# A change to a kernel

A Trainium2 kernel in raw Bass. Each change is traced through the code before it is run; then its result is given, and at the end why.

## The inputs

From the reference program:

~~~python
D_MODEL = 1024
BATCH = 1
SEQ = 2048
DEPTH = 1
CHUNK = 64
MIX_WIDTH = D_MODEL
ATTN_WIDTH = MIX_WIDTH // 2
SGU_WIDTH = MIX_WIDTH - ATTN_WIDTH
HEAD_DIM = 64
N_HEADS = ATTN_WIDTH // HEAD_DIM
KV_HEADS = 2
GQA_GROUP = N_HEADS // KV_HEADS
WINDOW = 128
WINDOW_CHUNKS = WINDOW // CHUNK
ROPE_THETA = 10000.0
SGU_BLOCK = 128
SGU_GROUPS = 4
SGU_GROUP_DIM = SGU_WIDTH // SGU_GROUPS
Q_DIM = N_HEADS * HEAD_DIM
KV_DIM = KV_HEADS * HEAD_DIM
IN_DIM = Q_DIM + 2 * KV_DIM + 2 * SGU_WIDTH
D_FF = int(math.ceil((8 * D_MODEL / 3) / 256) * 256)
NORM_EPS = 1e-6
NEG_INF = -1e30
kernel_name = "hymba_swa_sink_gmlp_sandwich_block"
_drawn_inputs = setup_inputs
def setup_inputs(seed: int = 0) -> dict:
    key = jax.random.key(seed)
    ks = jax.random.split(key, 18)
    f32 = jnp.float32
    def gain(k, n):
        return 1.0 + 0.05 * jax.random.normal(k, (DEPTH, n), f32)
    return {
        "x": jax.random.normal(ks[0], (BATCH, SEQ, D_MODEL), f32),
        "norm_mix_pre": gain(ks[1], D_MODEL),
        "norm_mix_post": gain(ks[2], D_MODEL),
        "w_in": jax.random.normal(ks[3], (DEPTH, D_MODEL, IN_DIM), f32) * D_MODEL ** -0.5,
        "attn_sinks": 0.5 * jax.random.normal(ks[4], (DEPTH, N_HEADS), f32),
        "sgu_ln_g": gain(ks[5], SGU_WIDTH),
        "sgu_ln_b": 0.02 * jax.random.normal(ks[6], (DEPTH, SGU_WIDTH), f32),
        "sgu_w": jax.random.normal(ks[7], (DEPTH, SGU_GROUPS, SGU_BLOCK, SGU_BLOCK), f32) * SGU_BLOCK ** -0.5,
        "sgu_b": 1.0 + 0.1 * jax.random.normal(ks[8], (DEPTH, SGU_GROUPS, SGU_BLOCK), f32),
        "norm_out_attn": gain(ks[9], ATTN_WIDTH),
        "norm_out_sgu": gain(ks[10], SGU_WIDTH),
        "w_out": jax.random.normal(ks[11], (DEPTH, MIX_WIDTH, D_MODEL), f32) * MIX_WIDTH ** -0.5,
        "norm_ffn_pre": gain(ks[12], D_MODEL),
        "norm_ffn_post": gain(ks[13], D_MODEL),
        "w_gate": jax.random.normal(ks[14], (DEPTH, D_MODEL, D_FF), f32) * D_MODEL ** -0.5,
        "w_up": jax.random.normal(ks[15], (DEPTH, D_MODEL, D_FF), f32) * D_MODEL ** -0.5,
        "w_down": jax.random.normal(ks[16], (DEPTH, D_FF, D_MODEL), f32) * D_FF ** -0.5,
    }
def setup_inputs(seed=0):
    import zlib
    import numpy as np
    out = dict(_drawn_inputs(seed))
    spreads = {}
    factors = {'attn_sinks': 8.0, 'sgu_ln_g': 3.015, 'sgu_ln_b': 7.019}
    for name, (base, spread) in spreads.items():
        noise = np.random.default_rng([zlib.crc32(name.encode()), seed]).standard_normal(out[name].shape)
        drawn = base * np.exp(spread * noise) if base else spread * noise
        out[name] = __import__('jax').numpy.asarray(drawn.astype(out[name].dtype))
    for name, factor in factors.items():
        out[name] = (out[name] * factor).astype(out[name].dtype)
    return out
~~~

## The kernel

This version passes the check below. Parts that the changes do not touch are left out, as marked.

~~~python
import numpy as np
import concourse.bass as bass
from concourse import mybir
F32 = mybir.dt.float32
F32R = mybir.dt.float32r
BF16 = mybir.dt.bfloat16
ALU = mybir.AluOpType
ACT = mybir.ActivationFunctionType
AX_X = mybir.AxisListType.X
P = 128
SEQ, D = 2048, 1024
KD = D // P
TILES = SEQ // P
# ... lines 14 to 23 left out
NB = SEQ // BLK
# ... lines 25 to 27 left out
NG = DFF // GW
# ... lines 29 to 38 left out
def build_kernel(nc, x, x_t, w_in, w_out, w_gu, w_dn, gain_in, gain_out, post_mix, pre_ffn,
                 post_ffn, sinks, ln_g, ln_b, sgu_wt, sgu_bt, rope, out):
    mix_d = nc.dram_tensor("mix_d", (SEQ, D), F32).ap()
    x1_d = nc.dram_tensor("x1_d", (SEQ, D), F32).ap()
# ... lines 43 to 46 left out
    def at(name, kb, shape, dt=F32):
        return nc.alloc_sbuf_tensor_at(name, [P] + list(shape), dt, offset=START + int(kb * KB))
# ... lines 49 to 85 left out
    xres = [at(f"xres{i}", 56 + 4 * i, [D]) for i in range(2)]
# ... lines 87 to 90 left out
    h2n = at("h2n", 116, [D])
    squares2 = at("squares2", 200, [D], BF16)
    s_at = [0, 16, 64, 120, 136, 152, 168]
    s_raw = [at(f"s_raw{i}", kb + 8, [BP, Q]) for i, kb in enumerate(s_at)]
    s_hi = [at(f"s_hi{i}", kb, [BP, Q], F32R) for i, kb in enumerate(s_at)]
    s_lo = [at(f"s_lo{i}", kb + 8, [BP, Q], F32R) for i, kb in enumerate(s_at)]
    t_at = [80, 32]
    t_raw = [at(f"t_raw{u}", kb, [8, Q]) for u, kb in enumerate(t_at)]
    t_lo = [at(f"t_lo{u}", kb, [8, Q], F32R) for u, kb in enumerate(t_at)]
    t_hi = [at(f"t_hi{u}", kb + 16, [7, Q], F32R) for u, kb in enumerate(t_at)]
    th = [at(f"th{i}", 184 + 2 * i, [512]) for i in range(2)]
# ... lines 102 to 107 stand in the diff
    tb_hi = [at(f"tb_hi{i}", kb, [NG, 512], F32R) for i, kb in enumerate(tb_hi_at)]
    tb_lo = [at(f"tb_lo{i}", kb, [NG, 512], F32R) for i, kb in enumerate(tb_lo_at)]
    sb_raw = [at(f"sb_raw{i}", kb, [NG, P]) for i, kb in enumerate((102, 131))]
    sb_hi = [at(f"sb_hi{i}", kb, [NG, P], F32R) for i, kb in enumerate((66, 120))]
    sb_lo = [at(f"sb_lo{i}", kb + 5.5, [NG, P], F32R) for i, kb in enumerate((66, 120))]
    y = at("y", 144, [TILES, D])
    postf = at("postf", 208, [D])
    squares3 = at("squares3", 212, [D], BF16)
    x1r = [at(f"x1r{i}", 112 + 4 * i, [D]) for i in range(2)]
    place = [218.0]
    def small(name, *shape):
# ... lines 119 to 167 left out
    mix_in, xres_in, x1_out, h2_out = pair("mix_in"), pair("xres_in"), pair("x1_out"), sem("h2_out")
    mixT_full, mixT_hi_done, mixT_split, mm2_full = sem("mixT_full"), sem("mixT_hi_done"), sem("mixT_split"), sem("mm2_full")
    ssm_done, msm_ready, rstdm_ready = sem("ssm_done"), sem("msm_ready"), sem("rstdm_ready")
    y_done, x1_done, ssy_done, msy_ready = sem("y_done"), sem("x1_done"), sem("ssy_done"), sem("msy_ready")
    rstdy_ready, h2n_done, h2T_full = sem("rstdy_ready"), sem("h2n_done"), sem("h2T_full")
# ... lines 173 to 180 left out
    th_done, sil_done, act_done, act_sums, act_out = sem("th_done"), sem("sil_done"), sem("act_done"), sem("act_sums"), sem("act_out")
    tb_in, tb_sub_in = [sem(f"tb_in{i}") for i in range(4)], pair("tb_sub_in")
    tb_sum, tb_hi_done, tb_split = sem("tb_sum"), sem("tb_hi_done"), sem("tb_split")
# ... lines 184 to 189 left out
    def rows(t):
        return bass.ds(t * P, P)
# ... lines 192 to 199 left out
    def add_x1(e, f):
# ... lines 201 to 203 left out
        e.tensor_tensor(y[:, t, :], y[:, t, :], x1r[f % 2][:, :], ALU.add).then_inc(out_done, 1)
# ... lines 205 to 208 left out
    def over_tiles(e, body):
        body(0, 0, 0, 0, True)
        body(0, 1, 1, 0, True)
        with e.Fori(1, TILES // 2 - 1) as j:
# ... lines 213 to 216 left out
    def over_groups(e, body):
        for b in range(NB):
            body(b * NG, b, True, False)
            with e.Fori(1, NG - 1) as g:
# ... lines 221 to 228 left out
    with block:
        @block.sync
        def _(e):
# ... lines 232 to 243 left out
            for dst, src in ((cs[:, 1:TILES, :], rope[:, 1:TILES, :]), (sgu_w[:, :, :], sgu_wt)):
                e.dma_start(dst, src).then_inc(consts, 16)
            for dst, src in ((sgub, sgu_bt), (sinkb, sinks), (lng, ln_g), (lnb, ln_b), (gcol_out, gain_out)):
                e.dma_start(dst[:, :], src).then_inc(consts, 16)
# ... lines 248 to 250 left out
            def tile(k, par, more, ahead=True):
                if more:
                    e.wait_ge(ssx_done, k + 3)
                    e.dma_start(xt[par][:, :], x[rows(k + 4), :]).then_inc(x_in[par], 16)
# ... lines 255 to 259 left out
                e.dma_start(mix_d[rows(k), :], mix[par][:, :]).then_inc(mix_out[par], 16)
            with e.Fori(0, TILES // 2 - 2) as j:
# ... lines 262 to 273 left out
            for p in range(2):
                e.wait_ge(rot_done, 2 * TILES)
                e.wait_ge(t_full[1], use_q(TILES - 1) + 1)
                e.dma_start(xres[p][:, :], x[p * P:(p + 1) * P, :]).then_inc(xres_in[p], 16)
# ... lines 278 to 282 left out
            def load_mix(k, par):
                e.wait_ge(mixT_full, 2 * k - 2)
                e.dma_start(mixin[par][:, :], mix_d[rows(k), :]).then_inc(mix_in[par], 16)
            def h2_store(j):
                e.wait_ge(sums_done, 4 * j + 4)
                e.dma_start(h2_d[j // BP, :, j % BP, :, :], quarters[:, 1:8, :]).then_inc(h2_out, 16)
# ... lines 289 to 294 left out
            def act_store(g):
                e.wait_ge(act_sums, 4 * g + 4)
                e.dma_start(act_d[g // NG, :, :, :, g % NG, :].rearrange("p s t n -> p (s t) n"),
                            ac[:, 1:8, :].rearrange("p s (t n) -> p (s t) n", n=P)).then_inc(act_out, 16)
            def tile2(k):
                j, par = k // 2, k % 2
                if k + 3 < TILES:
                    load_mix(k + 3, 1 - par)
                if k == TILES - 1:
                    e.wait_ge(mm2_full, TILES)
# ... lines 305 to 314 stand in the diff
                    if k < TILES - 1:
                        e.wait_ge(h2n_done, k)
                        e.wait_ge(x1_out[1 - par], 16 * (j + par))
                        e.dma_start(xres[1 - par][:, :], x[rows(k + 1), :]).then_inc(xres_in[1 - par], 16)
            for k in range(TILES):
                tile2(k)
                if k == 0:
                    e.wait_ge(wout_split, KD)
                if k == 1:
                    for p in range(2):
                        e.wait_ge(mix_out[p], 16 * (TILES // 2))
                if k == 9:
                    load_t(0)
                    e.wait_ge(h2_out, 16 * BP)
# ... lines 329 to 331 left out
            for g in range(GROUPS):
# ... lines 333 to 340 left out
                if g == NG - 1:
                    e.wait_ge(h2_out, 8 * TILES)
# ... lines 343 to 345 left out
            half = [slice(0, 6), slice(6, NG)]
            def load_tb(i, kh, nh, c):
                e.dma_start(tb_raw[i % 2][:, half[c], :], w_dn[kh, nh, :, half[c], :]).then_inc(tb_in[i % 2 * 2 + c], 16)
            def load_sub(i, kh, nh, c):
                e.dma_start(tb_sub[i % 2][:, half[c], :], w_dn[kh, nh, :, half[c], :]).then_inc(tb_sub_in[c], 16)
# ... lines 351 to 356 left out
            def load_x1(f):
                if f >= 2:
                    e.wait_ge(out_done, f - 1)
                e.dma_start(x1r[f % 2][:, :], x1_d[rows(final_tile(f)), :]).then_inc(x1r_in[f % 2], 16)
            def store_out(f):
                t = final_tile(f)
                e.wait_ge(out_done, f + 1)
                e.dma_start(out[rows(t), :], y[:, t, :]).then_inc(out_stored, 16)
            e.wait_ge(prod_done, 7 * (2 * GROUPS - 1))
            load_tb(0, 0, 0, 0)
            load_tb(0, 0, 0, 1)
            load_sb(0)
            e.wait_ge(prod_done, 7 * (2 * GROUPS - 1) + 5)
            load_sb(1)
            e.wait_ge(prod_done, 14 * GROUPS)
            for it in range(7 * TILES // 2):
                i, m = it // (TILES // 2), it % (TILES // 2)
                if it + 2 == BP:
                    e.wait_ge(act_out, 16 * GROUPS)
                if it + 2 < 7 * TILES // 2:
                    load_sb(it + 2)
                if m == 0 and 0 < i < 6:
                    e.wait_ge(dn_done, TILES // 2 * i)
# ... lines 380 to 398 stand in the diff
                    load_sub(4, 0, 0, m)
                if i == 4 and m < 2:
                    load_tb(5, 1, 1, m)
                if i == 4 and m == 2:
                    for p in range(2):
                        e.wait_ge(x1_out[p], 8 * TILES)
                    load_x1(0)
                    load_x1(1)
                if i == 5 and m < 2:
                    load_tb(6, 1, 0, m)
# ... lines 409 to 418 left out
        def _(e):
# ... lines 420 to 432 left out
            def tile(j, par, before, last, ahead):
# ... lines 434 to 439 left out
                e.tensor_tensor(qrot[:, :].rearrange("p (i kv d) -> p kv i d", kv=KVH, d=HD),
                                ropeA[:, 0:AW].rearrange(qv, kv=KVH, d=HD),
                                ropeB[:, 0:AW].rearrange(qv, kv=KVH, d=HD), ALU.add).then_inc(rot_done, 1)
                e.tensor_tensor(krot[:, :], ropeA[:, AW:AW + P], ropeB[:, AW:AW + P],
                                ALU.add).then_inc(rot_done, 1)
# ... lines 445 to 460 left out
                e.tensor_tensor(vn[:, :], vn1[:, :], lnb[:, :], ALU.add).then_inc(vn_ready, 1)
# ... lines 462 to 466 left out
            def tile2(j, par, before, last, ahead):
                k = 2 * j + par
                e.wait_ge(msm_ready, k + 1)
                e.tensor_tensor(rstdm[:, par:par + 1], msm[:, par:par + 1], mhalf[:, 0:1],
                                ALU.pow).then_inc(rstdm_ready, 1)
                e.wait_ge(msy_ready, k + 1)
                e.tensor_tensor(rstdy[:, par:par + 1], msy[:, par:par + 1], mhalf[:, 0:1],
                                ALU.pow).then_inc(rstdy_ready, 1)
            def t_sums(n, u):
                t = t_raw[u]
                e.wait_ge(t_in[u], 8 * (n - u) + 16)
                e.tensor_tensor(t[:, R3, :], t[:, B22, :], t[:, B12, :], ALU.subtract).then_inc(tsum_done, 1)
                e.tensor_tensor(t[:, R1, :], t[:, B12, :], t[:, B11, :], ALU.subtract).then_inc(tsum_done, 1)
                e.wait_ge(tsum_done, 4 * n + 2)
                e.tensor_tensor(t[:, R2, :], t[:, B22, :], t[:, R1, :], ALU.subtract).then_inc(tsum_done, 1)
# ... lines 482 to 484 left out
                e.tensor_tensor(t[:, R4, :], t[:, B21, :], t[:, R2, :], ALU.subtract).then_inc(tsum_done, 1)
            def corner(n, g, u):
                e.wait_ge(pcopy_done, 2 * n + 2)
                e.wait_ge(u3_done, n + 1)
                if u:
                    e.wait_ge(sil_done, 4 * g + 1)
                elif not isinstance(g, int) or g:
                    e.wait_ge(act_done, 4 * g - 3)
                e.tensor_tensor(v22[:, :], u3[:, :], p5[:, :], ALU.add).then_inc(v22_done, 1)
            def group(g, b, first, last):
                for u in range(2):
                    if not (last and u and b + 1 == NB):
                        t_sums(2 * g + u + 1, 1 - u)
                    corner(2 * g + u, g, u)
            tile2(0, 0, 0, 0, True)
            tile2(0, 1, 1, 0, True)
            with e.Fori(1, TILES // 2 - 1) as j:
                for par in range(2):
                    tile2(j, par, 2, 0, True)
            t_sums(0, 0)
            tile2(TILES // 2 - 1, 0, 2, 0, False)
            tile2(TILES // 2 - 1, 1, 2, 1, False)
            e.wait_ge(ssy_done, TILES)
            over_groups(e, group)
            for f in range(TILES):
                e.wait_ge(msf_ready, f + 1)
                if f >= 2:
                    e.wait_ge(yf_done, f - 1)
                e.tensor_tensor(rstdf[:, f % 2:f % 2 + 1], msf[:, f % 2:f % 2 + 1], mhalf[:, 0:1],
                                ALU.pow).then_inc(rstdf_ready, 1)
                if f < TILES - 1:
                    add_x1(e, f)
        @block.scalar
        def _(e):
# ... lines 519 to 571 left out
            def wout_hi_parts(first, end):
                if first == 0:
# ... lines 574 to 577 left out
                for c in range(first, end):
# ... lines 579 to 595 left out
            def quarter_copies(k, j, odd, first=False):
                if not (odd or first):
                    e.wait_ge(h2_out, 16 * j)
                for i in range(2):
                    e.wait_ge(h2T_full, 2 * k + i + 1)
                    e.activation(quarters[:, (0, 3)[i] if odd else 1 + i, :], S[:, i, :], ACT.Copy)\
                        .then_inc(quarter_done, 1)
            def tile2(j, par, before, last, ahead):
                k = 2 * j + par
                if not last and before:
                    mix_hi(k + 1, 1 - par)
                e.wait_ge(mm2_full, k + 1)
                e.activation(squares2[:, :], flat(M[par][:, :, :]), ACT.Square,
                             accum_out=ssm[:, par:par + 1]).then_inc(ssm_done, 1)
                e.wait_ge(ssm_done, k + 1)
                e.activation(msm[:, par:par + 1], ssm[:, par:par + 1], ACT.Copy, scale=1.0 / D,
                             bias=EPS).then_inc(msm_ready, 1)
                if before:
                    quarter_copies(k - 1, j, par == 0, before == 1)
                e.wait_ge(x1_done, k + 1)
                e.activation(squares2[:, :], xres[par][:, :], ACT.Square,
                             accum_out=ssy[:, par:par + 1]).then_inc(ssy_done, 1)
                e.wait_ge(ssy_done, k + 1)
                e.activation(msy[:, par:par + 1], ssy[:, par:par + 1], ACT.Copy, scale=1.0 / D,
                             bias=EPS).then_inc(msy_ready, 1)
            def s_hi_part(b, i):
                e.wait_ge(s_in[i], 16 * b + 16)
                e.activation(s_hi[i][:, :, :], s_raw[i][:, :, :], ACT.Copy).then_inc(s_hi_done, 1)
            def t_hi_parts(n, u):
                e.wait_ge(t_in[u], 8 * (n - u) + 16)
                if not isinstance(n, int) or n >= 2:
                    e.wait_ge(prod_done, 7 * n - 8)
                e.activation(t_hi[u][:, 0:3, :], t_raw[u][:, 1:4, :], ACT.Copy).then_inc(t_hi_done, 1)
                e.wait_ge(tsum_done, 4 * n + 2)
                e.activation(t_hi[u][:, 3:5, :], t_raw[u][:, 4:6, :], ACT.Copy).then_inc(t_hi_done, 1)
                e.wait_ge(tsum_done, 4 * n + 4)
# ... lines 632 to 645 stand in the diff
                if not isinstance(n, int) or n:
                    e.wait_ge(u2_done, n)
                e.activation(p1[:, :], GU[u][0], ACT.Copy).then_inc(pcopy_done, 1)
                e.wait_ge(prod_done, 7 * n + 2)
                if not isinstance(n, int) or n:
                    e.wait_ge(v22_done, n)
                e.activation(p5[:, :], GU[u][1], ACT.Copy).then_inc(pcopy_done, 1)
            def tanh(i, src):
                e.activation(th[i][:, :], src, ACT.Tanh, scale=0.5).then_inc(th_done, 1)
            def group(g, b, first, last):
                n = 2 * g
# ... lines 657 to 672 stand in the diff
                    e.wait_ge(sil_done, 4 * g - 1)
                tanh(0, v22[:, :])
                e.wait_ge(prod_done, 7 * n + 5)
                if not (first and b == 0):
                    e.wait_ge(sil_done, 4 * g)
                tanh(1, GU[0][0])
                e.wait_ge(v12_done, n + 1)
                e.wait_ge(sil_done, 4 * g + 1)
                tanh(0, v12[:, :])
                e.wait_ge(v21_done, n + 1)
                e.wait_ge(sil_done, 4 * g + 2)
                tanh(1, v21[:, :])
                copies(n + 1, 1)
                if not (last and b + 1 == NB):
                    t_hi_parts(n + 2, 0)
                if last and b + 1 < NB:
                    for i in range(4):
                        s_hi_part(b + 1, i)
            over_groups(e, group)
            half = [slice(0, 6), slice(6, NG)]
            def tb_hi_part(i, c):
                e.activation(tb_hi[i % 2][:, half[c], :], tb_raw[i % 2][:, half[c], :], ACT.Copy).then_inc(tb_hi_done, 1)
# ... lines 695 to 706 left out
                e.activation(msf[:, c], ssf[:, c], ACT.Copy, scale=1.0 / D, bias=EPS).then_inc(msf_ready, 1)
            for c in range(2):
                e.wait_ge(tb_in[c], 16)
                if c == 0:
                    e.wait_ge(prod_done, 7 * (2 * GROUPS - 1) + 2)
                tb_hi_part(0, c)
            e.wait_ge(prod_done, 7 * (2 * GROUPS - 1) + 3)
            sb_hi_part(0)
            for it in range(7 * TILES // 2):
                i, m = it // (TILES // 2), it % (TILES // 2)
                if it == 0:
# ... lines 718 to 727 stand in the diff
                        e.wait_ge(dn_done, TILES // 2 * i)
                    tb_hi_part(i + 1, c)
                if i == 5:
                    squares(m)
                if i == 6 and m:
                    squares(m + 7)
            squares(TILES - 1)
        @block.vector
        def _(e):
            def h_lo(m, par):
                e.wait_ge(h_hi_done, m + 1)
                e.tensor_tensor(hT_lo[par][:, :], hT_raw[par][:, :], hT_hi[par][:, :].bitcast(F32),
                                ALU.subtract).then_inc(h_split, 1)
# ... lines 741 to 757 left out
            def tile(j, par, before, last, ahead):
# ... lines 759 to 772 left out
                if not before:
                    e.wait_ge(consts, 16 * 7)
                    e.tensor_scalar(first_q, first_q, pbias[0:CH, 0:1], None, ALU.add).then_inc(masked, 1)
# ... lines 776 to 783 left out
                e.tensor_tensor(dsink[:, :], sinkb[:, :], mtop[:, :], ALU.subtract).then_inc(soft_ready, 1)
# ... lines 785 to 790 left out
                e.tensor_scalar(varm[:, :], mv[:, 1:2], EPS, None, ALU.add).then_inc(var_ready, 1)
# ... lines 792 to 794 left out
                e.tensor_scalar(vhat[:, :], gel[:, SW:2 * SW], mv[:, 0:1], rstdv[:, 0:1], ALU.subtract,
# ... lines 796 to 799 left out
                e.tensor_tensor(dtot[:, :], den[:, :], esink[:, :], ALU.add).then_inc(dtot_done, 1)
# ... lines 801 to 812 left out
                for g in range(SG):
                    ins = e.scalar_tensor_tensor(out=sB[:, chunk(g)], in0=S[:, 1, chunk(g)], scalar=sgub[:, g:g + 1],
                                                 in1=gel[:, chunk(g)], op0=ALU.add, op1=ALU.mult)
# ... lines 816 to 826 left out
            def wout_lo_parts(first, end):
                for c in range(first, end):
                    e.wait_ge(wout_hi_done, c + 1)
                    e.scalar_tensor_tensor(out=wout_lo[:, c, :], in0=wout_raw[c][:, :], scalar=gcol_out[:, c:c + 1],
                                           in1=wout_hi[:, c, :].bitcast(F32), op0=ALU.mult,
                                           op1=ALU.subtract).then_inc(wout_split, 1)
            def mix_lo(k, par):
                for i in range(2):
                    e.wait_ge(mixT_hi_done, 2 * k + i + 1)
                    half = slice(i * 512, (i + 1) * 512)
                    e.tensor_tensor(mixT_lo[par][:, half], T[i][:, :], mixT_hi[par][:, half].bitcast(F32),
                                    ALU.subtract).then_inc(mixT_split, 1)
            h_lo(0, 0)
            e.wait_ge(gains_in, 16)
            for i in range(len(PIECES)):
                c, w, raw, hi, lo = piece(i)
                e.wait_ge(win_hi_done, i + 1)
                e.scalar_tensor_tensor(out=lo, in0=raw, scalar=gcol_in[:, c:c + 1],
                                       in1=hi.bitcast(F32), op0=ALU.mult,
                                       op1=ALU.subtract).then_inc(win_split, 1)
# ... lines 847 to 852 left out
            def pair_sums(j):
                e.wait_ge(quarter_done, 4 * j + 4)
                q = quarters
                if not isinstance(j, int) or j:
                    e.wait_ge(h2_out, 16 * j)
                e.tensor_tensor(q[:, 4, :], q[:, 0, :], q[:, 3, :], ALU.add).then_inc(sums_done, 1)
                e.tensor_tensor(q[:, 6, :], q[:, 1, :], q[:, 0, :], ALU.subtract).then_inc(sums_done, 1)
                e.wait_ge(sums_done, 4 * j + 1)
                e.tensor_tensor(q[:, 5, :], q[:, 4, :], q[:, 1, :], ALU.subtract).then_inc(sums_done, 1)
                e.wait_ge(sums_done, 4 * j + 3)
                e.tensor_tensor(q[:, 7, :], q[:, 2, :], q[:, 5, :], ALU.subtract).then_inc(sums_done, 1)
            def tile2(j, par, before, last, ahead):
                k = 2 * j + par
                if not last and before:
                    mix_lo(k + 1, 1 - par)
                e.wait_ge(rstdm_ready, k + 1)
                e.scalar_tensor_tensor(out=ytmp[:, :], in0=flat(M[par][:, :, :]), scalar=rstdm[:, par:par + 1],
                                       in1=postm[:, :], op0=ALU.mult, op1=ALU.mult).then_inc(y_done, 1)
                e.wait_ge(xres_in[par], 16 * (j + 1))
                e.wait_ge(y_done, k + 1)
                e.tensor_tensor(xres[par][:, :], ytmp[:, :], xres[par][:, :], ALU.add).then_inc(x1_done, 1)
                if before:
                    if par == 0:
                        pair_sums(j - 1)
                    e.wait_ge(h2T_full, 2 * k)
                e.wait_ge(rstdy_ready, k + 1)
                e.scalar_tensor_tensor(out=h2n[:, :], in0=xres[par][:, :], scalar=rstdy[:, par:par + 1],
                                       in1=pref[:, :], op0=ALU.mult, op1=ALU.mult).then_inc(h2n_done, 1)
            def s_lo_part(b, i):
                e.wait_ge(s_hi_done, 7 * b + i + 1)
                e.tensor_tensor(s_lo[i][:, :, :], s_raw[i][:, :, :], s_hi[i][:, :, :].bitcast(F32),
                                ALU.subtract).then_inc(s_split, 1)
            def t_lo_parts(n, u):
                e.wait_ge(tsum_done, 4 * n + 4)
                for c, (first, end) in enumerate(((1, 4), (4, 6), (6, 8))):
                    e.wait_ge(t_hi_done, 3 * n + c + 1)
                    e.tensor_tensor(t_lo[u][:, first:end, :], t_raw[u][:, first:end, :],
# ... lines 890 to 903 stand in the diff
                e.wait_ge(pcopy_done, 2 * n + 1)
                e.tensor_tensor(u2[:, :], GU[u][2], p1[:, :], ALU.add).then_inc(u2_done, 1)
                e.wait_ge(prod_done, 7 * n + 4)
                e.wait_ge(u2_done, n + 1)
                if not isinstance(n, int) or n:
                    e.wait_ge(v22_done, n)
                e.tensor_tensor(u3[:, :], GU[u][3], u2[:, :], ALU.add).then_inc(u3_done, 1)
            def upper(n, u):
                e.wait_ge(prod_done, 7 * n + 6)
                e.tensor_tensor(v12[:, :], GU[u][1], u2[:, :], ALU.add).then_inc(v12_done, 1)
            def lower(n, u):
                e.wait_ge(prod_done, 7 * n + 7)
# ... lines 916 to 925 stand in the diff
                e.wait_ge(v22_done, 2 * g + 2)
                gated(3, v22[:, :])
                e.wait_ge(prod_done, 14 * g + 12)
                gated(1, GU[1][0])
            def upper_end(g):
                upper(2 * g + 1, 1)
                e.wait_ge(v12_done, 2 * g + 2)
                gated(2, v12[:, :])
            def gated_end(g):
                e.wait_ge(v21_done, 2 * g + 2)
                gated(0, v21[:, :])
                e.wait_ge(act_done, 4 * g + 4)
                e.tensor_tensor(ac[:, 4, :], ac[:, 0, :], ac[:, 3, :], ALU.add).then_inc(act_sums, 1)
                e.tensor_tensor(ac[:, 6, :], ac[:, 1, :], ac[:, 0, :], ALU.subtract).then_inc(act_sums, 1)
                e.wait_ge(act_sums, 4 * g + 1)
                e.tensor_tensor(ac[:, 5, :], ac[:, 4, :], ac[:, 1, :], ALU.subtract).then_inc(act_sums, 1)
                e.wait_ge(act_sums, 4 * g + 3)
                e.tensor_tensor(ac[:, 7, :], ac[:, 2, :], ac[:, 5, :], ALU.subtract).then_inc(act_sums, 1)
            def group(g, b, first, last):
                n = 2 * g
                begin, switch, final = first and b == 0, last and b + 1 < NB, last and b + 1 == NB
# ... lines 947 to 955 stand in the diff
                    e.wait_ge(v21_done, n)
                else:
# ... lines 958 to 970 stand in the diff
                silu(4 * g + 3, 2, 0, v12[:, :])
                lower(n, 0)
                silu(4 * g + 4, 0, 1, v21[:, :])
                chain(n + 1, 1)
                if not final:
                    t_lo_parts(n + 2, 0)
                else:
                    tb_lo_part(0, 0)
                    tb_lo_part(0, 1)
                    sb_lo_part(0)
# ... lines 981 to 986 stand in the diff
                    s_lo_part(b + 1, 3)
                upper_end(g)
                if switch:
                    lower(n + 1, 1)
                    s_lo_part(b + 1, 4)
                if final:
                    lower(n + 1, 1)
                    gated_end(g)
            half = [slice(0, 6), slice(6, NG)]
            def tb_lo_part(i, c):
                e.wait_ge(tb_hi_done, 2 * i + c + 1)
                e.tensor_tensor(tb_lo[i % 2][:, half[c], :], tb_raw[i % 2][:, half[c], :],
                                tb_hi[i % 2][:, half[c], :].bitcast(F32), ALU.subtract).then_inc(tb_split, 1)
            def sb_lo_part(it):
                e.wait_ge(sb_hi_done, it + 1)
                e.tensor_tensor(sb_lo[it % 2][:, :, :], sb_raw[it % 2][:, :, :], sb_hi[it % 2][:, :, :].bitcast(F32),
                                ALU.subtract).then_inc(sb_split, 1)
            over_groups(e, group)
# ... lines 1005 to 1034 stand in the diff
                even, odd = y[:, 2 * m, :], y[:, 2 * m + 1, :]
                dn = DN[it % 2]
                e.wait_ge(dn_done, it + 1)
                if i == 0:
                    ins = e.tensor_copy(even[:, low], dn)
                else:
                    e.wait_ge(y_added, it - TILES // 2 + 1)
                if i == 1:
                    ins = e.tensor_tensor(even[:, high], dn, even[:, low], ALU.add)
                if i == 2:
                    ins = e.tensor_tensor(odd[:, high], dn, even[:, high], ALU.add)
                if i == 3:
                    ins = e.tensor_tensor(odd[:, low], dn, odd[:, high], ALU.add)
                if i == 4:
                    e.tensor_tensor(odd[:, high], dn, odd[:, high], ALU.add)
                if i in (4, 5):
                    ins = e.tensor_tensor(even[:, high], dn, even[:, high], ALU.add)
                if i == 6:
                    ins = e.tensor_tensor(even[:, low], dn, even[:, low], ALU.add)
# ... lines 1054 to 1059 left out
            for it in range(7 * TILES // 2):
# ... lines 1061 to 1064 left out
                if it == TILES // 2:
                    e.wait_ge(act_out, 16 * GROUPS)
# ... lines 1067 to 1076 left out
        def _(e):
# ... lines 1078 to 1107 left out
            def first_products(first, end):
                for c in range(first, end):
# ... lines 1110 to 1115 left out
            def tile(j, par, before, last, ahead):
# ... lines 1117 to 1143 left out
                for i in range(PAIRS):
                    for half, keys in enumerate((kA[par], kB)):
                        for kv in range(KVH):
                            r = slice(kv * HD, (kv + 1) * HD)
                            ins = e.matmul(S[half * CH:(half + 1) * CH, kv, chunk(i)],
                                           qT[r, i * P + half * CH:i * P + (half + 1) * CH], keys[r, :],
# ... lines 1150 to 1171 left out
                for h in range(NH):
                    kv = h // PAIRS
                    for half, vals in enumerate((vA[par], vB)):
                        ins = e.matmul(S[half * CH:(half + 1) * CH, 0, h * HD:(h + 1) * HD],
                                       probsT[:, h * P + half * CH:h * P + (half + 1) * CH],
# ... lines 1177 to 1183 left out
            def h2_transposes(k, first=False):
                e.wait_ge(h2n_done, k + 1)
                if not first:
                    e.wait_ge(quarter_done, 2 * k)
                for i in range(2):
                    for c in range(4):
                        ins = e.transpose(S[:, i, chunk(c)], h2n[:, chunk(4 * i + c)], ident[:, :])
                    ins.then_inc(h2T_full, 1)
            def tile2(j, par, before, last, ahead):
                k = 2 * j + par
                if not last:
                    mix_transposes(k + 1, j + par, 1 - par)
                e.wait_ge(mixT_split, 2 * k + 2)
                if before == 2:
                    e.wait_ge(y_done, k - 1)
                if before == 0:
                    ins = first_products(KD // 2, KD)
                else:
                    for a in range(2):
                        for c in range(KD):
                            w = slice(a * 512, (a + 1) * 512)
                            ins = three(M[par][:, a, :], mixT_hi[par][:, chunk(c)], mixT_lo[par][:, chunk(c)],
                                        wout_hi[:, c, w], wout_lo[:, c, w], c == 0, c == KD - 1)
                ins.then_inc(mm2_full, 1)
                if before:
                    if before == 1:
                        e.wait_ge(aO_done, TILES)
                    h2_transposes(k - 1, before == 1)
            over_tiles(e, tile2)
            def up_half(n, g, u, first, begin):
                for i, (s, t) in enumerate(UP_PRODUCTS):
                    if not begin and i == 0:
                        e.wait_ge((sil_done, act_done)[u], 4 * g - 2)
                    if not begin and i in (1, 3):
# ... lines 1218 to 1220 left out
                    if first and u == 0:
                        e.wait_ge(s_split, 7 * (0 if begin else 1) + i + 1)
                    if begin and i == 0 and u:
                        e.wait_ge(y_done, TILES)
                    if begin and i == 2:
# ... lines 1226 to 1228 left out
                            e.wait_ge(y_done, TILES - 1)
                    if i in (4, 5):
                        e.wait_ge(pcopy_done, 2 * n + i - 3)
                    if i == 6:
                        e.wait_ge(u3_done, n + 1)
                    bank = GU[u][i if i < 4 else (0, 1, 3)[i - 4]]
                    for k in range(HK):
                        w = slice(k * P, (k + 1) * P)
                        hi, lo = t_hi[u][:, t - 1, w], t_lo[u][:, t, w]
                        e.matmul(bank, hi, s_hi[i][:, :, w], start=i < 4 and k == 0, stop=False, skip_group_check=True)
# ... lines 1239 to 1245 stand in the diff
                up_half(2 * g, g, 0, first, begin)
                up_half(2 * g + 1, g, 1, first, begin)
            for b in range(NB):
                group(b * NG, b, True, False)
                with e.Fori(1, NG) as g:
                    group(b * NG + g, b, False, False)
            def down(it, par, first):
                e.wait_ge(sb_split, it + 1)
                if not first:
                    e.wait_ge(y_added, it - 1)
# ... lines 1256 to 1260 left out
            for i in range(7):
                tb_hi_of, tb_lo_of = tb_hi[i % 2], tb_lo[i % 2]
# ... lines 1263 to 1266 left out
                with e.Fori(1 if i == 0 else 0, TILES // 4) as j:
# ... lines 1268 to 1304 left out
~~~

## The check

Each version is built for the chip and then run in the instruction-level simulator with its race detector on. The run must end, and the outputs must be finite and agree with the reference within bounds. A version can fail by a data race, a semaphore race, a deadlock, NaN or inf, wrong values, a read of memory that it has not written, or a refusal by the build. The simulator fills memory that was never written with NaN and refuses most reads of bytes that still belong to an earlier tile. The race detector takes semaphore waits and drains, with what follows from them, as order. Queue order serves between TensorE's matmuls and transposes, except in the row-tile case below; on another engine it does not order a compute instruction's write after an earlier compute instruction's read, whatever the distance. It also counts as data races, when nothing orders them, two engines on one PSUM bank and 32-partition quadrant, reads included; two matmuls from different row tiles of one tiling mode into one bank and quadrant; and two Pool instructions in which different Q7 cores both read or both write the same 16 partitions, the cores being counted from each operand's start partition. A wait on an engine's compute instruction covers its earlier compute instructions. Most reads of SBUF or PSUM bytes last written under another tensor's name are refused, padding included.

## Change 1, to the kernel above

~~~diff
--- before.py
+++ after.py
@@ -102,6 +102,7 @@
     p1, p5, u2, u3 = (at(n, 188 + 2 * i, [512]) for i, n in enumerate(("p1", "p5", "u2", "u3")))
     v12, v21, v22 = (at(n, 196 + 2 * i, [512]) for i, n in enumerate(("v12", "v21", "v22")))
     ac = at("ac", 202, [8, 512])
+    sil = at("sil", 110, [4, 512])
     tb_hi_at, tb_lo_at = [0, 22], [80, 44]
     tb_raw = [at(f"tb_raw{i}", kb, [NG, 512]) for i, kb in enumerate(tb_lo_at)]
     tb_sub = [at(f"tb_sub{i}", kb, [NG, 512]) for i, kb in enumerate(tb_hi_at)]
@@ -305,10 +306,11 @@
                     load_s(0, 3)
                     load_s(0, 4)
                     load_t(1)
+                e.wait_ge(x1_done, k + 1)
+                e.dma_start(x1_d[rows(k), :], xres[par][:, :]).then_inc(x1_out[par], 16)
+                if k == TILES - 1:
                     load_s(0, 5)
                     load_s(0, 6)
-                e.wait_ge(x1_done, k + 1)
-                e.dma_start(x1_d[rows(k), :], xres[par][:, :]).then_inc(x1_out[par], 16)
                 if k:
                     if par == 0:
                         h2_store(j - 1)
@@ -380,19 +382,17 @@
                 if it == 0:
                     act_store(GROUPS - 1)
                 if i == 0:
-                    if m < 2:
-                        load_tb(1, 1, 1, m)
-                        load_sub(1, 0, 1, m)
+                    if m in (1, 2):
+                        load_tb(1, 1, 1, m - 1)
                     if m in (3, 4):
-                        e.wait_ge(tb_sum, m - 2)
-                        load_sub(1, 0, 0, m - 3)
-                    if m == 2:
+                        load_sub(1, 0, 1, m - 3)
+                    if m == 5:
                         e.dma_start(postf[:, :], post_ffn).then_inc(post_in, 16)
                 if i == 1 and m < 2:
                     load_tb(2, 1, 1, m)
                     load_sub(2, 0, 1, m)
                 if i == 2 and m in (2, 3):
-                    e.wait_ge(tb_sum, 8)
+                    e.wait_ge(tb_sum, 10)
                     load_sub(3, 1, 0, m - 2)
                 if i == 3 and m < 2:
                     load_tb(4, 0, 1, m)
@@ -632,14 +632,16 @@
                 e.activation(t_hi[u][:, 5:7, :], t_raw[u][:, 6:8, :], ACT.Copy).then_inc(t_hi_done, 1)
             tile2(0, 0, 0, 0, True)
             tile2(0, 1, 1, 0, True)
-            with e.Fori(1, TILES // 2 - 1) as j:
+            with e.Fori(1, TILES // 2 - 2) as j:
                 for par in range(2):
                     tile2(j, par, 2, 0, True)
             s_hi_part(0, 0)
+            tile2(TILES // 2 - 2, 0, 2, 0, True)
             s_hi_part(0, 1)
+            t_hi_parts(0, 0)
+            tile2(TILES // 2 - 2, 1, 2, 0, True)
+            s_hi_part(0, 2)
             tile2(TILES // 2 - 1, 0, 2, 0, False)
-            t_hi_parts(0, 0)
-            s_hi_part(0, 2)
             tile2(TILES // 2 - 1, 1, 2, 1, False)
             def copies(n, u):
                 e.wait_ge(prod_done, 7 * n + 1)
@@ -657,16 +659,17 @@
                 if first and b == 0:
                     s_hi_part(0, 3)
                     s_hi_part(0, 4)
-                    quarter_copies(TILES - 1, 0, True)
-                    s_hi_part(0, 5)
-                    s_hi_part(0, 6)
-                    for p in range(2):
-                        e.wait_ge(x1_out[p], 8 * TILES)
                     e.wait_ge(h2n_done, TILES)
                 if first and b:
                     for i in range(4, 7):
                         s_hi_part(b, i)
                 copies(n, 0)
+                if first and b == 0:
+                    s_hi_part(0, 5)
+                    s_hi_part(0, 6)
+                    quarter_copies(TILES - 1, 0, True)
+                    for p in range(2):
+                        e.wait_ge(x1_out[p], 8 * TILES)
                 t_hi_parts(n + 1, 1)
                 e.wait_ge(v22_done, n + 1)
                 if not (first and b == 0):
@@ -718,10 +721,12 @@
                     e.wait_ge(prod_done, 7 * (2 * GROUPS - 1) + 4)
                 if it + 1 < 7 * TILES // 2:
                     sb_hi_part(it + 1)
-                if m in (5, 6) and i < 6:
-                    c = m - 5
-                    if i < 4:
-                        e.wait_ge(tb_sum, (4, 6, 10, 12)[i] - 1 + c)
+                if m in (5, 6 if i else 7) and i < 6:
+                    c = m // 6
+                    if i == 0:
+                        e.wait_ge(tb_sum, 3 + 3 * c)
+                    elif i < 4:
+                        e.wait_ge(tb_sum, (8, 12, 14)[i - 1] - 1 + c)
                     else:
                         e.wait_ge(tb_in[(i + 1) % 2 * 2 + c], (32, 64)[i - 4])
                     if i:
@@ -890,14 +895,16 @@
                                     t_hi[u][:, first - 1:end - 1, :].bitcast(F32), ALU.subtract).then_inc(t_split, 1)
             tile2(0, 0, 0, 0, True)
             tile2(0, 1, 1, 0, True)
-            with e.Fori(1, TILES // 2 - 1) as j:
+            with e.Fori(1, TILES // 2 - 2) as j:
                 for par in range(2):
                     tile2(j, par, 2, 0, True)
-            tile2(TILES // 2 - 1, 0, 2, 0, False)
             s_lo_part(0, 0)
+            tile2(TILES // 2 - 2, 0, 2, 0, True)
             s_lo_part(0, 1)
             t_lo_parts(0, 0)
+            tile2(TILES // 2 - 2, 1, 2, 0, True)
             s_lo_part(0, 2)
+            tile2(TILES // 2 - 1, 0, 2, 0, False)
             tile2(TILES // 2 - 1, 1, 2, 1, False)
             def chain(n, u):
                 e.wait_ge(prod_done, 7 * n + 3)
@@ -916,10 +923,10 @@
                 e.tensor_tensor(v21[:, :], GU[u][3], u2[:, :], ALU.add).then_inc(v21_done, 1)
             def silu(count, slot, i, src):
                 e.wait_ge(th_done, count)
-                e.scalar_tensor_tensor(out=ac[:, slot, :], in0=th[i][:, :], scalar=1.0, in1=src,
+                e.scalar_tensor_tensor(out=sil[:, slot, :], in0=th[i][:, :], scalar=1.0, in1=src,
                                        op0=ALU.add, op1=ALU.mult).then_inc(sil_done, 1)
             def gated(slot, src):
-                e.scalar_tensor_tensor(out=ac[:, slot, :], in0=ac[:, slot, :], scalar=0.5, in1=src,
+                e.scalar_tensor_tensor(out=ac[:, slot, :], in0=sil[:, slot, :], scalar=0.5, in1=src,
                                        op0=ALU.mult, op1=ALU.mult).then_inc(act_done, 1)
             def gated_start(g):
                 e.wait_ge(sil_done, 4 * g + 4)
@@ -947,9 +954,6 @@
                 if begin:
                     s_lo_part(0, 3)
                     s_lo_part(0, 4)
-                    pair_sums(TILES // 2 - 1)
-                    s_lo_part(0, 5)
-                    s_lo_part(0, 6)
                 elif first:
                     s_lo_part(b, 5)
                     s_lo_part(b, 6)
@@ -958,13 +962,19 @@
                     lower(n - 1, 1)
                     gated_end(g - 1)
                 chain(n, 0)
+                if begin:
+                    s_lo_part(0, 5)
+                    s_lo_part(0, 6)
                 t_lo_parts(n + 1, 1)
+                if begin:
+                    pair_sums(TILES // 2 - 1)
                 if first and not begin:
                     gated_end(g - 1)
                 if begin:
-                    e.wait_ge(h2_out, 8 * TILES)
+                    e.wait_ge(h2T_full, 2 * TILES)
+                    e.wait_ge(x1_done, TILES)
                 else:
-                    e.wait_ge(act_out, 16 * g)
+                    e.wait_ge(act_done, 4 * g)
                 silu(4 * g + 1, 3, 0, v22[:, :])
                 silu(4 * g + 2, 1, 1, GU[0][0])
                 upper(n, 0)
@@ -981,6 +991,10 @@
                 if switch:
                     s_lo_part(b + 1, 0)
                     s_lo_part(b + 1, 1)
+                if begin:
+                    e.wait_ge(h2_out, 8 * TILES)
+                else:
+                    e.wait_ge(act_out, 16 * g)
                 gated_start(g)
                 if switch:
                     s_lo_part(b + 1, 2)
@@ -1005,30 +1019,40 @@
             def tb_sums(i, c, op):
                 e.tensor_tensor(tb_raw[i % 2][:, half[c], :], tb_raw[i % 2][:, half[c], :],
                                 tb_sub[i % 2][:, half[c], :], op).then_inc(tb_sum, 1)
+            def add_back(c, n):
+                e.wait_ge(tb_in[2 + c], 16)
+                if n:
+                    e.wait_ge(tb_sum, 3 * c + n)
+                e.tensor_tensor(tb_raw[1][:, half[c], :], tb_raw[1][:, half[c], :],
+                                (tb_hi, tb_lo)[n][0][:, half[c], :].bitcast(F32), ALU.add).then_inc(tb_sum, 1)
             def tb_work(i, m):
                 if i == 0 and m in (2, 3):
-                    e.wait_ge(tb_in[m], 16)
-                    e.wait_ge(tb_sub_in[m - 2], 16)
-                    tb_sums(1, m - 2, ALU.subtract)
-                if i == 0 and m in (4, 5):
-                    e.wait_ge(tb_sub_in[m - 4], 32)
-                    e.wait_ge(tb_sum, m - 3)
-                    tb_sums(1, m - 4, ALU.add)
+                    add_back(0, m - 2)
+                if i == 0 and m == 4:
+                    e.wait_ge(tb_sub_in[0], 16)
+                    e.wait_ge(tb_sum, 2)
+                    tb_sums(1, 0, ALU.subtract)
+                if i == 0 and m in (5, 6):
+                    add_back(1, m - 5)
+                if i == 0 and m == 6:
+                    e.wait_ge(tb_sub_in[1], 16)
+                    e.wait_ge(tb_sum, 5)
+                    tb_sums(1, 1, ALU.subtract)
                 if i in (1, 3) and m in (3, 4):
                     e.wait_ge(tb_in[m - 3], (32, 48)[i // 2])
-                    e.wait_ge(tb_sub_in[m - 3], (48, 80)[i // 2])
+                    e.wait_ge(tb_sub_in[m - 3], (32, 64)[i // 2])
                     tb_sums(i + 1, m - 3, ALU.subtract)
                 if i == 2 and m in (0, 1):
                     e.wait_ge(dn_done, TILES)
                     e.tensor_tensor(tb_raw[1][:, half[m], :], tb_hi[1][:, half[m], :].bitcast(F32),
                                     tb_lo[1][:, half[m], :].bitcast(F32), ALU.add).then_inc(tb_sum, 1)
                 if i == 2 and m in (3, 4):
-                    e.wait_ge(tb_sub_in[m - 3], 64)
-                    e.wait_ge(tb_sum, 4 + m)
+                    e.wait_ge(tb_sub_in[m - 3], 48)
+                    e.wait_ge(tb_sum, 6 + m)
                     e.tensor_tensor(tb_raw[1][:, half[m - 3], :], tb_sub[1][:, half[m - 3], :],
                                     tb_raw[1][:, half[m - 3], :], ALU.subtract).then_inc(tb_sum, 1)
-                if i < 6 and m in (5, 6):
-                    tb_lo_part(i + 1, m - 5)
+                if i < 6 and m in (5, 6 if i else 7):
+                    tb_lo_part(i + 1, m // 6)
             def drain(it):
                 i, m = it // (TILES // 2), it % (TILES // 2)
                 low, high = slice(0, 512), slice(512, D)
@@ -1239,7 +1263,7 @@
                         e.matmul(bank, hi, s_lo[i][:, :, w], start=False, stop=False, skip_group_check=True)
                         ins = e.matmul(bank, lo, s_hi[i][:, :, w], start=False, stop=k == HK - 1, skip_group_check=True)
                     ins.then_inc(prod_done, 1)
-                    if begin and u == 0 and i == 1:
+                    if begin and u == 0 and i == 3:
                         h2_transposes(TILES - 1)
             def group(g, b, first, last):
                 begin = first and b == 0
~~~

### Trace

1. Hunks in order.
 - New `sil`, [4,512] F32, at 110 KB.
 - Sync: at k = 15, `load_s(0,5)` and `load_s(0,6)` move behind the x1 store.
 - Sync, down phase: fewer `load_sub` calls, new m slots, `tb_sum` wait 8 becomes 10.
 - Scalar: the tile2 loop is shortened to `Fori(1, TILES // 2 - 2)`. `s_hi_part(0,0..2)` and `t_hi_parts(0,0)` are placed among tiles 12 to 14.
 - Scalar, first group: `copies(0,0)` goes ahead of `quarter_copies(15)` and the x1_out waits.
 - Scalar: new `tb_sum` thresholds.
 - Vector: the same loop shortening, with `s_lo_part` and `t_lo_parts(0,0)` earlier.
 - Vector: `silu` writes `sil`, and `gated` reads it into `ac`.
 - Vector: `pair_sums(7)` and s_lo 5, 6 move later, and the h2_out/act_out waits move before `gated_start`.
 - Vector: `add_back` replaces the first subtract and add.
 - TensorE: `h2_transposes(15)` moves from i == 1 to i == 3.

2. Bytes of `sil`. It takes 8 KB, 110 to 118. `t_hi[0]` has 7 rows of 2 KB from 96 and ends at 110. `s_hi[3]` starts at 120. `h2n` (116 to 120) and `x1r[0]` (112 to 116) overlap it. Is `h2n` still being read by the transposes at the first silu? `e.wait_ge(h2T_full, 2 * TILES)` = 32 comes first, and 32 is reached only after `h2_transposes(15)`. `x1r[0]` is loaded at i = 4, long after the last gated read, with down products in between that need later Vector splits. The buffers on lines 87 to 90 are left out. The added `x1_done` wait covers Vector's own last read of `ytmp`, wherever that lies.

3. Who writes `sil` before `gated` reads it? Slots 3, 1, 2 and 0 are written by the four silu calls. `gated_start` waits `sil_done, 4 * g + 4`. The next group's silu waits `act_done, 4 * g`, which covers the previous four reads. The Trainium skill's Vector engine page says that the pipeline drain does not make a same-engine read-after-write safe; the waits supply that order here. `ac` is now written first by `gated`, after h2_out or act_out.

4. First-group order, taken alone. TensorE's products i = 0 to 3 need `s_split` 1 to 4, and Vector's s_lo 3 comes before `chain`. Scalar's `copies(0,0)` needs prod_done 1 and 2, and gives pcopy_done 1 and 2. The transposes after product 4 need h2n_done 16 and quarter_done 30, the latter from `quarter_copies(14)` inside Scalar's tile 15. Product 5 needs `s_split` 5 (s_lo 4), and product 6 needs 6 (s_lo 5, after `chain(0,0)`). s_hi 5 follows `copies(0,0)`, which needs only prod_done 2. No circle appears here. The PSUM bank map is left out.

5. Scalar's tile2 sequence by hand, with TILES = 16. The other loops show that Fori excludes its end: Scalar's old loop `Fori(1, 7)` was followed by `tile2(7, ...)`, and TensorE's `Fori(1, NG)` follows one peeled group. The new Scalar order is k = 0, 1, then j = 1..5 (k = 2..11), `s_hi_part(0,0)`, `tile2(6,0)` (k = 12), `s_hi_part(0,1)`, `t_hi_parts(0,0)`, `tile2(6,1)` (k = 13), `s_hi_part(0,2)`, then k = 14 and 15.

6. What does `t_hi_parts(0,0)` wait for?
 - `t_in[0]` ≥ 16. `load_t(0)` is issued on sync at k == 9, so that is reachable.
 - `e.wait_ge(tsum_done, 4 * n + 2)` = 2.
 - `e.wait_ge(tsum_done, 4 * n + 4)` = 4.
 The printed increments of `tsum_done` are all in `t_sums`, in the block that also runs the `pow` tile2.

7. Where is `t_sums(0,0)` in that block? No hunk falls in its lines. It runs `tile2(0,0)`, `tile2(0,1)`, `with e.Fori(1, TILES // 2 - 1)`, so j = 1..6 and k = 2..13, and only then `t_sums(0, 0)`. Its k = 13 trip starts with `e.wait_ge(msm_ready, k + 1)` = 14.

8. Who gives `msm_ready` 14? Each Scalar `tile2` gives one, in `.then_inc(msm_ready, 1)`, so tiles 0 to 12 give 13. The fourteenth is in Scalar's `tile2(6, 1, ...)`, which now stands behind `t_hi_parts(0,0)`. The circle:
 - Scalar waits for tsum_done ≥ 2, which is still 0.
 - The pow engine waits for msm_ready ≥ 14, which stays at 13, and cannot issue `t_sums(0,0)`.
 Could the wait be met from elsewhere? `corner` and later `t_sums` stand further down the same queue. Before the change Scalar issued `t_hi_parts(0,0)` after its `tile2(7,0)` (k = 14). The pow engine had then passed k = 13 and could reach its t_sums. The old order was sound; the new one is not.

9. Does any other engine break it? Vector's `t_lo_parts(0,0)` now also stands before its k = 13 tile, and its `tsum_done` ≥ 4 wait blocks as well. Vector's k = 13 work needs rstdm_ready 14 from the pow engine in any case. TensorE and sync then stop for want of later y_done, x1_done and h2n_done. Two engines are thus held by tsum_done, with no exit.

10. Remaining counts for the down phase. At i = 0, `add_back(0, ·)` brings tb_sum to 2, the subtract to 3, `add_back(1, ·)` to 5 (its second part waits 4), and the last subtract to 6. Scalar waits 3 and 6. At i = 1 the sum reaches 8 (waits 7, 8). At i = 2, m 0 and 1 give 10 (the sync wait), and m 3 and 4 wait 9 and 10 and give 12 (waits 11, 12). At i = 3 it reaches 14 (waits 13, 14). For `tb_sub_in` per half: 16 at i = 0, 32 for i = 1, 48 for i = 2, 64 for i = 3, as the new thresholds say. `m // 6` maps 5 to 0, and 6 and 7 to 1. These agree.

11. Weighing. Step 8 is certain on every schedule, since it is a circle of program order on two queues, and it is reached at tile 13, before any group or down work. A race from the earlier s_hi or s_lo parts against buffers on left-out lines is possible but unsupported by the printed lines. The forecast is a hang in the second phase: Scalar on `tsum_done` ≥ 2, the pow engine on `msm_ready` ≥ 14.

Verdict before the run: it deadlocks (chance of passing: 3 in 100).

### Result

The version deadlocked.

~~~text
DeadlockException: Deadlock detected!
simulate(): machine quiescent with 30 timeline(s) still parked — deadlock:
  core 0 I-1012: parked on SemWait { wait: SyncWait { sync_type: semaphore, id: 182, ant_name: Some("msm_ready"), wait_mode: sem_ge_reg, wait_value: None, wait_reg: Some("Pool_tmp_1009") }, receive_overhead_ns: 35 }
  core 0 I-1816: parked on SemWait { wait: SyncWait { sync_type: semaphore, id: 204, ant_name: Some("tsum_done"), wait_mode: sem_ge_imm, wait_value: Some(2), wait_reg: None }, receive_overhead_ns: 8 }
  core 0 I-3054: parked on SemWait { wait: SyncWait { sync_type: semaphore, id: 204, ant_name: Some("tsum_done"), wait_mode: sem_ge_imm, wait_value: Some(4), wait_reg: None }, receive_overhead_ns: 11 }
  core 0 I-470: parked on SemWait { wait: SyncWait { sync_type: semaphore, id: 185, ant_name: Some("x1_done"), wait_mode: sem_ge_imm, wait_value: Some(14), wait_reg: None }, receive_overhead_ns: 0 }
[cut]
~~~

## Trying a fix

Steps 6 to 8 found it: I-1816 is parked on `tsum_done` 2, I-3054 on `tsum_done` 4, and Pool's I-1012 on `msm_ready`, 14 by the trace. `t_sums(0, 0)` must precede Pool's k = 13, which keeps the intended early splits.

~~~diff
--- before.py
+++ after.py
@@ -499,8 +499,10 @@
             tile2(0, 0, 0, 0, True)
             tile2(0, 1, 1, 0, True)
-            with e.Fori(1, TILES // 2 - 1) as j:
+            with e.Fori(1, TILES // 2 - 2) as j:
                 for par in range(2):
                     tile2(j, par, 2, 0, True)
+            tile2(TILES // 2 - 2, 0, 2, 0, True)
             t_sums(0, 0)
+            tile2(TILES // 2 - 2, 1, 2, 0, True)
             tile2(TILES // 2 - 1, 0, 2, 0, False)
             tile2(TILES // 2 - 1, 1, 2, 1, False)
~~~

Pool now needs `msm_ready` and `msy_ready` 13, both given by Scalar's k = 12, and `t_in[0]`, loaded from k == 9, before the four sums. Scalar and Vector can then split and reach k = 13. All sixteen pow tiles remain. The risk is a second fault that the hang hid: early split buffers over left-out tensors, or the moved first-group and down-phase waits. The printed counts agree, so passing is more likely. Chance of passing: 77 in 100.

The patched version passed the check.

The run confirms that no circle is left and that the check's bounds hold; the patched version was not run on a chip. The patch cures the fault: `t_sums(0, 0)` now precedes Pool's k = 13 tile, and the change's early splits stay. Placing it directly before Pool's k = 12 tile would also break the circle; the body of `load_t` and some of the buffers are on left-out lines. The moved waits and the down-phase edits passed together, none tested alone. The forecast left the left-out buffers open.

## Why change 1 failed

The rule comes from the code: a wait must not stand ahead, in its own queue, of the work that its producer awaits. Before the change, `t_hi_parts(0, 0)` stood after Scalar's k = 14 tile, so Pool had all it needed to pass k = 13 and issue the sums. A chip would hang too; the Trainium skill's page on debugging hangs lists unsatisfiable semaphore waits as a cause.

The trace in hindsight. The trace's forecast was right, and steps 7 and 8 decided it. One side remark in step 9 is wrong: TensorE does not stop for `y_done` or `h2n_done`. Its tile 14 waits for `y_done` 13, which Vector's tiles 0 to 12 have given. What it lacks at the latest is `mixT_split` 30, because `mix_lo(14, 0)` stands in Vector's k = 13 tile. Sync does stop for `x1_done`, and the circle of step 8 does not rest on that remark. Step 1 is loose on `add_back`: it takes the place of the first add alone, and the subtract stays and now follows it. Step 2 leaves out `x1r[1]`, at 116 to 120, which also overlaps `sil`; it is loaded beside `x1r[0]` at i = 4. Step 4 left the PSUM bank map open and step 11 the buffers on left-out lines. The patched version keeps the `sil`, `add_back` and transpose edits unchanged, so the simulator run settles those doubts for its check, not for the chip.

To carry over. When waiting work is moved before a peeled loop trip on one engine, list the trips that the producing engine runs before its increment, and check that none needs a trip now placed behind the moved wait.
